# A change to a kernel

A Trainium2 kernel in raw Bass. Each change is traced through the code before it is run; then its result is given, and at the end why.

## The inputs

From the reference program:

~~~python
D_MODEL = 2048
BATCH = 1
SEQ = 256
DEPTH = 1
GLA_HEADS = 4
GLA_DK = D_MODEL // 2 // GLA_HEADS
GLA_DV = D_MODEL // GLA_HEADS
GLA_KEY_WIDTH = GLA_HEADS * GLA_DK
GLA_VAL_WIDTH = GLA_HEADS * GLA_DV
GLA_LOW_RANK = 16
GLA_TAU = 16.0
GLA_CHUNK = 64
GLA_NORM_EPS = 1e-5
LRU_WIDTH = D_MODEL
LRU_BLOCKS = 8
LRU_BLOCK = LRU_WIDTH // LRU_BLOCKS
LRU_C = 8.0
CONV_WIDTH = 4
D_FF = -(-8 * D_MODEL // (3 * 256)) * 256
N_BRANCHES = 2
DEEPNORM_ALPHA = (2 * DEPTH) ** 0.25
DEEPNORM_BETA = (8 * DEPTH) ** -0.25
LN_EPS = 1e-5
SPLIT_SIZES = (GLA_KEY_WIDTH, GLA_KEY_WIDTH, GLA_VAL_WIDTH, GLA_VAL_WIDTH, GLA_LOW_RANK,
               LRU_WIDTH, LRU_WIDTH, N_BRANCHES * D_MODEL)
SPLIT_POINTS = [sum(SPLIT_SIZES[:i + 1]) for i in range(len(SPLIT_SIZES) - 1)]
IN_COLS = sum(SPLIT_SIZES)
kernel_name = "hybrid_gla_rglru_deepnorm"
~~~

The reference program's inputs, by name, type and shape:

~~~text
x: float32 [1, 256, 2048]
w_in: float32 [1, 2048, 14352]
gla_w_alpha: float32 [1, 16, 1024]
gla_b_alpha: float32 [1, 1024]
gla_norm_g: float32 [1, 512]
gla_w_o: float32 [1, 2048, 2048]
conv_w: float32 [1, 4, 2048]
conv_b: float32 [1, 2048]
lru_w_a: float32 [1, 8, 256, 256]
lru_b_a: float32 [1, 2048]
lru_w_x: float32 [1, 8, 256, 256]
lru_b_x: float32 [1, 2048]
lru_lambda: float32 [1, 2048]
rnn_w_o: float32 [1, 2048, 2048]
w_out: float32 [1, 2048, 2048]
ln1_g: float32 [1, 2048]
ln1_b: float32 [1, 2048]
w_gate_up: float32 [1, 2048, 11264]
w_down: float32 [1, 5632, 2048]
ln2_g: float32 [1, 2048]
ln2_b: float32 [1, 2048]
~~~

## The kernel

This version passes the check below. Parts that the changes do not touch are left out, as marked.

~~~python
from contextlib import ExitStack
import numpy as np
import concourse.bass as bass
# ... lines 4 to 9 stand in the diff
D = 2048
T = 256
TT = T // P
KT = D // P
HEADS = 4
DK = 256
# ... lines 16 to 18 left out
RANK = 16
TAU = 16.0
LRU_C = 8.0
CONV = 4
FF = 5632
# ... lines 24 to 33 left out
RING = 4
SLOTS = 8
GROUP = 256
N_RX, N_LG, N_HEAD, N_B, N_A, N_OUT, N_FFN, N_DOWN = 4, 1, 16, 8, 8, 4, FF // GROUP, FF // P // 4
# ... lines 38 to 41 left out
I_A = I_B + N_B
I_OUT = I_A + N_A
# ... lines 44 to 47 left out
G_HEAD = G_RX + 2 * N_RX
G_B = G_HEAD + 6 * HEADS
G_A = G_B + 2 * N_B
# ... lines 51 to 53 left out
_at = 0
for _name, _n in (("conv_w", CONV * KT), ("conv_b", KT), ("b_a", KT), ("b_x", KT), ("lambda", KT),
                  ("b_alpha", HEADS * DK // P), ("norm_g", DV // P), ("ln1_g", KT), ("ln1_b", KT)):
# ... lines 57 to 62 stand in the diff
    def __init__(self, eng, sem, trip=0, per=0):
        self.eng, self.sem, self.base, self.n, self.per = eng, sem, trip * per, 0, per
    def step(self, instruction):
        instruction.then_inc(self.sem, 1)
        self.n += 1
    def wait(self):
        self.eng.wait_ge(self.sem, self.base + self.n)
    def end(self):
        assert self.n == self.per, (self.n, self.per)
def build(nc, x, w_in, w_alpha, w_o, lru_w, rnn_o, w_out, w_gu, w_down, params, ln1_g, ln1_b, ln2_g, ln2_b, out):
    with ExitStack() as ctx:
        def sb(name, shape, dt=F32, stack=ctx):
            return stack.enter_context(nc.sbuf_tensor(name, shape, dt))
        def sem(name):
            return ctx.enter_context(nc.semaphore(name))
        raw = sb("raw", [P, RING, PIECE])
        w_hi = sb("w_hi", [P, RING, PIECE], F32R)
        w_lo = sb("w_lo", [P, RING, PIECE], F32R)
        x_t = sb("x_t", [P, KT, 2 * T], F32R)
# ... lines 82 to 87 stand in the diff
            lr_raw = sb("lr_raw", [P, KT, P], stack=st)
            lr_hi = sb("lr_hi", [P, KT, P], F32R, stack=st)
            lr_lo = sb("lr_lo", [P, KT, P], F32R, stack=st)
            x_in = sb("x_in", [P, TT, D], stack=st)
        with ExitStack() as st:
            gates_pre = sb("gates_pre", [P, KT, 2 * T], stack=st)
        with ExitStack() as st:
            h_ff = sb("h_ff", [P, FF // P, T], stack=st)
            tok_g1 = sb("tok_g1", [P, D], stack=st)
            tok_b1 = sb("tok_b1", [P, D], stack=st)
        o_t = sb("o_t", [P, KT, 2 * T], F32R)
        b_t = sb("b_t", [P, KT, 2 * T], F32R)
        with ExitStack() as st:
            merged = sb("merged", [P, KT, T], stack=st)
            yb = sb("yb", [P, 2, T], stack=st)
            stage = sb("stage", [P, 4, 2 * T], F32R, stack=st)
            res = sb("res", [P, TT, D], stack=st)
            ln_t = sb("ln_t", [P, 2, 4, P], stack=st)
            stats = sb("stats", [P, TT, 4, 6], stack=st)
            mv = sb("mv", [P, TT, 4], stack=st)
        with ExitStack() as st:
            rx_pad = sb("rx_pad", [P, 2, 2, T + CONV - 1], stack=st)
# ... lines 110 to 127 stand in the diff
        e_pos = sb("e_pos", [P, 2, T])
        e_neg = sb("e_neg", [P, 2, T])
        qk_dec = sb("qk_dec", [P, 2, 2, T])
        k_end = sb("k_end", [P, 2, T])
        k_end_t = sb("k_end_t", [P, TT, DK])
# ... lines 133 to 135 left out
        o_sq = ri[:, :, :].rearrange("p a (b t) -> p a b t", b=4)
        o_g = qk_dec[:, :, :, :].rearrange("p a b t -> p (a b) t")
        raw_landed = [sem(f"raw_landed{s}") for s in range(RING)]
# ... lines 139 to 145 stand in the diff
        lam_exp = sem("lam_exp")
        dve_pro, dve_rx, dve_head, dve_ln = sem("dve_pro"), sem("dve_rx"), sem("dve_head"), sem("dve_ln")
        lam_pre = sem("lam_pre")
# ... lines 149 to 157 stand in the diff
        v_out, chunk_done, state_ready, o_done = sem("v_out"), sem("chunk_done"), sem("state_ready"), sem("o_done")
        sq_ready, ms_done, og_ready, og_hi, og_lo = (
            sem("sq_ready"), sem("ms_done"), sem("og_ready"), sem("og_hi"), sem("og_lo"))
        act_ready, b_ready, b_hi, b_lo = sem("act_ready"), sem("b_ready"), sem("b_hi"), sem("b_lo")
        gated, merged_ready, ff_ready = sem("gated"), sem("merged_ready"), sem("ff_ready")
        stage_hi, stage_ready = sem("stage_hi"), sem("stage_ready")
        res_landed, tok_landed, z_ready, mv_ready, z_norm = (
            sem("res_landed"), sem("tok_landed"), sem("z_ready"), sem("mv_ready"), sem("z_norm"))
        ln_turned, ln_out, ln_hi, ln_lo = sem("ln_turned"), sem("ln_out"), sem("ln_hi"), sem("ln_lo")
# ... lines 167 to 172 stand in the diff
            return par[:, bass.ds(PAR[name] + i, n)]
        block = ctx.enter_context(nc.Block())
        @block.sync
        def _(sp):
            w_in_v = w_in.rearrange("(k p) c -> p k c", p=P)
            for c in range(4):
                sp.dma_start(x_in[:, :, c * 512:(c + 1) * 512],
                             x[:, c * 512:(c + 1) * 512].rearrange("(t p) d -> p t d", p=P)).then_inc(x_landed[c], 16)
            sp.dma_start(par[:, :], params).then_inc(par_landed, 16)
            def load(it, p, source, first=False):
                if not first:
                    sp.wait_ge(lo_ready, SLOTS * it + p - RING + 1)
# ... lines 185 to 188 left out
                sp.dma_start(dst, source).then_inc(raw_landed[s], 16)
            def columns(w, it, half, col, first=False):
                for q in range(4):
                    load(it, 4 * half + q, w[:, 4 * q:4 * q + 4, bass.ds(col, GROUP)], first)
# ... lines 193 to 199 stand in the diff
                columns(w_in_v, j + I_RX, 1, rx(j, 1))
            for p in range(SLOTS):
                load(I_LG, p, lru_w[p])
            w_v = w_in.rearrange("(q k p) c -> q p k c", p=P, k=2)
            with sp.Fori(0, HEADS) as j:
                it = 4 * j + I_HEAD
                columns(w_in_v, it, 0, COL_Q + DK * j)
                columns(w_in_v, it, 1, COL_K + DK * j)
                for p in range(SLOTS):
                    load(it + 1, p, w_v[p, :, :, bass.ds(COL_V + DV * j, DV)])
                columns(w_in_v, it + 2, 0, COL_G + DV * j)
                columns(w_in_v, it + 2, 1, COL_G + DV * j + GROUP)
                columns(w_in_v, it + 3, 0, COL_RY + 2 * GROUP * j)
# ... lines 213 to 225 stand in the diff
                    load(j + I_OUT, p, w_rows[bass.ds(4 * j + p // 2, 1), p % 2].rearrange("a p c -> (a p) c"))
            w_gu_v = w_gu.rearrange("(k p) c -> p k c", p=P)
            with sp.Fori(0, N_FFN) as j:
                columns(w_gu_v, j + I_FFN, 0, GROUP * j)
                columns(w_gu_v, j + I_FFN, 1, FF + GROUP * j)
            w_rows2 = w_down.rearrange("(k p) (h c) -> k h p c", p=P, c=PIECE)
            with sp.Fori(0, N_DOWN) as j:
                for p in range(SLOTS):
                    load(j + I_DOWN, p, w_rows2[bass.ds(4 * j + p // 2, 1), p % 2].rearrange("a p c -> (a p) c"))
            sp.wait_ge(pool_res, TT)
            sp.dma_start(tok_g1[:, :], ln2_g.to_broadcast([P, D])).then_inc(ln2_landed, 16)
            sp.dma_start(tok_b1[:, :], ln2_b.to_broadcast([P, D])).then_inc(ln2_landed, 16)
            for tt in range(TT):
                for ready, part in ((out_ready, slice(0, LN_DVE)), (out_ready_pool, slice(LN_DVE, D))):
                    sp.wait_ge(ready, tt + 1)
                    sp.dma_start(out[tt * P:(tt + 1) * P, part], res[:, tt, part]).then_inc(stored, 16)
            sp.wait_ge(stored, 16 * 2 * TT)
        @block.tensor
        def _(pe):
            def mm(o, w, m, start, stop):
                return nc.tensor.matmul(o, w, m, start=start, stop=stop)
            def arrived(it, p):
                pe.wait_ge(lo_ready, SLOTS * it + p + 1)
# ... lines 249 to 255 left out
            def piece(it, p, moving, banks):
# ... lines 257 to 263 left out
                last.then_inc(piece_done, 1)
            def group(it, half, moving, g, after=()):
                if g is not None:
                    pe.wait_ge(group_read, g - 1)
                for q in range(4):
                    piece(it, 4 * half + q, moving, 2 * half)
                    if q < len(after) and after[q]:
                        after[q]()
            def token_tile(p, at, act, banks, n_of, first, last):
                s = p % RING
                for tt in range(TT):
                    hi, lo = act[:, tt * P:(tt + 1) * P], act[:, T + tt * P:T + (tt + 1) * P]
                    for n in range(n_of):
                        bank = banks(tt, n)
                        m = slice(at + n * 512, at + (n + 1) * 512)
                        mm(psum[:, bank, :], hi, w_hi[:, s, m], first, False)
                        mm(psum[:, bank, :], hi, w_lo[:, s, m], False, False)
                        r = mm(psum[:, bank, :], lo, w_hi[:, s, m], False, last)
                return r
            pe.sem_inc(ms_done, FREE)
            pe.wait_ge(consts, 2)
            for q in range(KT // 2):
                if q % 2 == 0:
                    pe.wait_ge(x_landed[q // 2], 16)
                for k in range(2):
                    for tt in range(TT):
# ... lines 290 to 303 left out
            for p in range(SLOTS):
                arrived(I_LG, p)
                s, base = p % RING, 4 * (p % 2)
                if p == 0:
                    pe.wait_ge(group_read, G_HEAD)
                if p == 1:
                    pe.wait_ge(lr_ready, 1)
                if p >= 2:
                    pe.wait_ge(lg_read, p - 1)
                pe.wait_ge(conv_lo, FREE + p + 1)
                for kt in range(2):
                    for g in range(4):
                        w = slice(kt * 512 + g * P, kt * 512 + (g + 1) * P)
                        last = tile_product(base + g, w_hi[:, s, w], w_lo[:, s, w], b_t[:, 2 * p + kt, :],
                                            kt == 0, kt == 1)
                last.then_inc(piece_done, 1)
            pe.wait_ge(lg_read, SLOTS)
# ... lines 321 to 327 stand in the diff
                    r.then_inc(alpha_done, 1)
                def keys_and_scores():
                    pe.wait_ge(dec_ready, FREE + 3 * j + 3)
                    pe.wait_ge(alpha_out, j + 1)
                    for tt in range(TT):
                        for c in range(2):
                            nc.tensor.transpose(psum[:, 4, tt * DK + c * P:tt * DK + (c + 1) * P],
# ... lines 335 to 342 left out
                def chunk(n):
# ... lines 344 to 349 left out
                    else:
                        pe.wait_ge(state_ready, FREE + 3 * j + n)
# ... lines 352 to 362 left out
                def mean_square():
# ... lines 364 to 369 left out
                group(it, 1, x_t, g + 1)
                for p in range(SLOTS):
                    arrived(it + 1, p)
                    if p == 0:
                        pe.wait_ge(og_ready, FREE + 2 * j)
                    for i in range(2):
# ... lines 376 to 392 stand in the diff
                    if p % 2 == 0:
                        pe.wait_ge(stage_ready, done + p // 2 + 1)
                    r = token_tile(p, 0, stage[:, p // 2, :], lambda tt, n: 4 * tt + 2 * (p % 2) + n, 2,
                                   first_it and p < 2, last_it and p >= SLOTS - 2)
                    r.then_inc(piece_done, 1)
            pe.wait_ge(group_read, G_FFN)
# ... lines 399 to 414 left out
            pe.wait_ge(group_read, G_END)
# ... lines 416 to 420 left out
        def _(act):
            A = nc.scalar.activation
            def split(it, p, ahead=RING):
                s = p % RING
                if ahead:
                    act.wait_ge(piece_done, SLOTS * it + p + 1)
                act.wait_ge(raw_landed[s], 32 * it + 16 * ((p + ahead) // RING + 1))
                A(w_hi[:, s, :], raw[:, s, :], ACT.Copy).then_inc(hi_ready, 1)
# ... lines 429 to 440 left out
            A(lamt[:, 1, :], lamt[:, 0, :], ACT.Exp, scale=-1.0).then_inc(lam_exp, 1)
            with act.Fori(0, N_RX) as j:
                for p in range(SLOTS):
                    split(j + I_RX, p)
                    if p % 4 == 3:
                        half = p // 4
                        copy_corr(half)
                        act.wait_ge(group_read, 2 * j + half + 1)
                        act.wait_ge(conv_lo, FREE + 2 * j + half)
                        for c in range(2):
                            t = 4 * j + 2 * half + c
                            r = A(conv_y[:, c, :], rx_pad[:, half, c, 0:T], ACT.Identity,
                                  bias=pcol("conv_b", t), scale=pcol("conv_w", t))
                            r.then_inc(tap0, 1)
                    if p in (5, 7):
                        half = p // 7
                        act.wait_ge(conv_out, 2 * j + half + 1)
                        A(b_t[:, bass.ds(4 * j + 2 * half, 2), 0:T], conv_y[:, :, :], ACT.Copy).then_inc(conv_hi, 1)
            act.wait_ge(lr_done, 1)
            A(corr[0:RANK, 0, :], psum[0:RANK, 4, T:2 * T], ACT.Copy).then_inc(lr_corr, 1)
            for p in range(SLOTS):
                split(I_LG, p)
                if p == 0:
                    act.wait_ge(lr_ready, 1)
                act.wait_ge(lg_read, p)
# ... lines 466 to 508 stand in the diff
                        A(e_neg[:, :, :], bc[:, :, :], ACT.Exp, scale=-1.0 / TAU).then_inc(e_neg_ready, 1)
                    if p == 1:
# ... lines 511 to 527 stand in the diff
                    if p % 4 == 3:
                        half = p // 4
                        copy_corr(half)
                        act.wait_ge(group_read, 6 * j + G_HEAD + 3 + half)
                        if half == 0:
# ... lines 533 to 569 stand in the diff
            def token_major(it, j, source, last_it):
                for p in range(SLOTS):
                    if not (last_it and p >= SLOTS - RING and source is h_ff):
                        split(it, p)
                    if p % 2 == 1 and not last_it:
                        m = p // 2
                        act.wait_ge(piece_done, SLOTS * it + p + 1)
# ... lines 577 to 580 left out
            for tt in range(TT):
                act.wait_ge(ln_inv, tt + 1)
                A(mv[:, tt, 2:3], mv[:, tt, 2:3], ACT.Sqrt).then_inc(ln_root, 1)
                act.wait_ge(mv_ready, tt + 1)
                A(res[:, tt, :], res[:, tt, :], ACT.Identity, bias=mv[:, tt, 3:4], scale=mv[:, tt, 2:3])\
                    .then_inc(z_norm, 1)
            for n in range(8):
# ... lines 588 to 593 stand in the diff
                    if p == 3:
                        copy_corr(0)
                        act.wait_ge(group_read, 2 * j + G_FFN + 1)
                        act.wait_ge(ff_ready, FREE + j)
                        A(yb[:, :, :], gsum[:, :, :], ACT.Silu).then_inc(act_ready, 1)
                    if p == 7:
                        copy_corr(1)
            act.wait_ge(ff_ready, FREE + N_FFN)
# ... lines 602 to 606 left out
            for tt in range(TT):
                act.wait_ge(ln_inv, TT + tt + 1)
                A(mv[:, tt, 2:3], mv[:, tt, 2:3], ACT.Sqrt).then_inc(ln_root, 1)
# ... lines 610 to 613 left out
        def _(dve):
            tt_op, ts_op, stt = nc.vector.tensor_tensor, nc.vector.tensor_scalar, nc.vector.scalar_tensor_tensor
            def split(it, p, ahead=RING):
                s = p % RING
                dve.wait_ge(hi_ready, SLOTS * it + p + ahead + 1)
                tt_op(w_lo[:, s, :], raw[:, s, :], w_hi[:, s, :].bitcast(F32), ALU.subtract).then_inc(lo_ready, 1)
            def group_sum(to, half, g):
                dve.wait_ge(corr_out, g + 1)
# ... lines 622 to 628 stand in the diff
            pro.step(nc.vector.memset(one_col[:, :], 1.0))
            for q in range(KT // 2):
                dve.wait_ge(x_hi_out, q + 1)
                tt_op(x_t[:, 2 * q:2 * q + 2, T:2 * T], psum[:, q, :].rearrange("p (k t) -> p k t", k=2),
                      x_t[:, 2 * q:2 * q + 2, 0:T].bitcast(F32), ALU.subtract).then_inc(x_lo_out, 1)
# ... lines 634 to 636 left out
            tt_op(lr_lo[:, :, :], lr_raw[:, :, :], lr_hi[:, :, :].bitcast(F32), ALU.subtract).then_inc(lr_lo_ready, 1)
            dve.wait_ge(par_landed, 16)
            lam = pcol("lambda", 0, KT)
            stt(lamt[:, 0, :], lam, -1.0, lam, ALU.mult, ALU.max).then_inc(lam_pre, 1)
# ... lines 641 to 643 left out
            pro.wait()
            pro.step(nc.vector.reciprocal(s_, s_))
            pro.wait()
            pro.step(tt_op(s_, s_, y, ALU.mult))
            pro.wait()
            pro.step(tt_op(z_, s_, s_, ALU.mult))
            pro.step(nc.vector.memset(acc, 1.0 / (2 * LOG1P_TERMS - 1)))
            for n in range(LOG1P_TERMS - 2, -1, -1):
                pro.wait()
                pro.step(tt_op(acc, acc, z_, ALU.mult))
                pro.wait()
# ... lines 655 to 663 left out
            per = 2 * 2 * (CONV - 2)
            with dve.Fori(0, N_RX) as j:
                own = Steps(dve, dve_rx, j, per)
                for p in range(SLOTS):
                    split(j + I_RX, p)
                    if p % 4 == 3:
# ... lines 670 to 672 left out
                        tt_op(rx_pad[:, half, :, CONV - 1:], psum[:, 2 * half:2 * half + 2, 0:T],
                              corr[:, 2 * half:2 * half + 2, :], ALU.add).then_inc(group_read, 1)
                        for k in range(1, CONV):
                            if k == 1:
                                dve.wait_ge(tap0, 2 * b + 2)
                            else:
                                own.wait()
# ... lines 680 to 692 left out
            tt_op(lr_t[:, :], psum[0:RANK, 4, 0:T], corr[0:RANK, 0, :], ALU.add).then_inc(lr_ready, 1)
            for p in range(SLOTS):
                split(I_LG, p)
                dve.wait_ge(lg_corr, p + 1)
                for g, name in enumerate(("b_a", "b_x")):
                    for c in range(2):
                        t = 2 * p + c
# ... lines 700 to 729 stand in the diff
                        dve.wait_ge(dec_ready, FREE + 3 * j)
                        for c in range(2):
                            own.step(ts_op(e_pos[:, c, :], psum[:, 4, c * T:(c + 1) * T], pcol("b_alpha", 2 * j + c), None,
                                           ALU.add))
                        own.wait()
                        stt(e_neg[:, :, :], e_pos[:, :, :], -1.0, e_pos[:, :, :], ALU.mult, ALU.max).then_inc(alpha_out, 1)
                    if p == 2:
# ... lines 737 to 742 stand in the diff
                        dve.wait_ge(mask_ready, 1)
                        dve.wait_ge(k_diff, FREE + j)
# ... lines 745 to 758 stand in the diff
                        dve.wait_ge(e_pos_ready, j + 1)
                        dve.wait_ge(group_read, g + 2)
                        dve.wait_ge(og_lo, FREE + j)
                        stt(qk_dec[:, 0, :, :], q_h[:, :, :], DK ** -0.5, e_pos[:, :, :], ALU.mult, ALU.mult)\
                            .then_inc(dec_ready, 1)
                        dve.wait_ge(e_neg_ready, j + 1)
                        tt_op(qk_dec[:, 1, :, :], k_h[:, :, :], e_neg[:, :, :], ALU.mult).then_inc(dec_ready, 1)
# ... lines 766 to 777 stand in the diff
                        dve.wait_ge(state_ready, FREE + 3 * j + n)
                        for c in range(2):
                            if n == 0:
                                r = nc.vector.tensor_copy(state[:, c, :], psum[:, 6 + c, :])
                            else:
                                at = n * CHUNK + CHUNK - 1
# ... lines 784 to 805 stand in the diff
                                      rstd[:, tt:tt + 1, :].to_broadcast([P, 4, P]), ALU.mult)
                            r.then_inc(o_done, 1)
                        dve.wait_ge(o_done, FREE + 2 * j + 2)
                        dve.wait_ge(act_ready, 4 * j + 2)
                        for b in range(4):
# ... lines 811 to 817 stand in the diff
                            .then_inc(og_lo, 1)
                    if p % 4 == 3:
                        half = p // 4
                        dve.wait_ge(act_ready, 4 * j + 2 + half)
# ... lines 822 to 828 stand in the diff
                        tile = bass.ds(4 * j + 2 * half, 2)
                        tt_op(b_t[:, tile, T:2 * T], gsum[:, :, :], b_t[:, tile, 0:T].bitcast(F32), ALU.subtract)\
                            .then_inc(b_lo, 1)
                own.end()
            dve.wait_ge(b_lo, FREE + 2 * HEADS)
            for k, base in enumerate((I_B, I_A)):
                gb = G_B + 2 * k * N_B
                with dve.Fori(0, N_B) as j:
                    for p in range(SLOTS):
# ... lines 838 to 846 stand in the diff
                            if k == 0:
                                tt_op(to, gsum[:, :, :], yb[:, :, :], ALU.mult).then_inc(merged_ready, 1)
                            else:
                                tt_op(yb[:, :, :], gsum[:, :, :], yb[:, :, :], ALU.mult).then_inc(gated, 1)
                                dve.wait_ge(gated, j + 1)
                                tt_op(to, to, yb[:, :, :], ALU.add).then_inc(merged_ready, 1)
# ... lines 853 to 864 left out
            def norm_stats(n, tt, end):
                own = Steps(dve, dve_ln)
                own.n = n
                for b in range(4):
                    dve.wait_ge(piece_done, SLOTS * end - 1 + b // 2)
# ... lines 870 to 911 left out
            with dve.Fori(0, N_FFN) as j:
                for p in range(SLOTS):
# ... lines 914 to 917 left out
                    if p == 7:
# ... lines 919 to 921 left out
                        tt_op(h_ff[:, bass.ds(2 * j, 2), :], gsum[:, :, :], yb[:, :, :], ALU.mult)\
                            .then_inc(ff_ready, 1)
            dve.wait_ge(ff_ready, FREE + N_FFN)
# ... lines 925 to 934 left out
            for tt in range(TT):
                dve.wait_ge(z_norm, TT + tt + 1)
                o = res[:, tt, 0:LN_DVE]
                tt_op(o, o, tok_g1[:, 0:LN_DVE], ALU.mult).then_inc(scaled, 1)
                dve.wait_ge(scaled, tt + 1)
                tt_op(o, o, tok_b1[:, 0:LN_DVE], ALU.add).then_inc(out_ready, 1)
        @block.gpsimd
        def _(pool):
            pool.memset(ident[:, :], 0.0).then_inc(pool_set, 1)
            pool.memset(ones_dv[:, :], 1.0 / DV).then_inc(consts, 1)
            pool.memset(chunk_mask[:, :], 1.0).then_inc(pool_set, 1)
            pool.wait_ge(pool_set, 2)
# ... lines 947 to 957 stand in the diff
                    pool.affine_select(out=s, in_=s, compare_op=ALU.is_ge, fill=0.0, base=0,
                                       pattern=[[0, TT], [1, CHUNK]], channel_multiplier=-1).then_inc(sc_masked, 1)
            pool.wait_ge(tok_landed, 32)
            pool.wait_ge(ln_turned, 8)
            for tt in range(TT):
                z = res[:, tt, :]
                pool.tensor_tensor(z, z, tok_g1[:, :], ALU.mult).then_inc(res_step, 1)
                pool.wait_ge(res_step, 2 * tt + 1)
                pool.tensor_tensor(z, z, tok_b1[:, :], ALU.add).then_inc(res_step, 1)
                pool.wait_ge(res_step, 2 * tt + 2)
                pool.tensor_scalar(z, z, ALPHA, None, ALU.mult).then_inc(pool_res, 1)
            pool.wait_ge(ln2_landed, 32)
            for tt in range(TT):
                pool.wait_ge(z_norm, TT + tt + 1)
                o = res[:, tt, LN_DVE:D]
                pool.tensor_tensor(o, o, tok_g1[:, LN_DVE:D], ALU.mult).then_inc(res_step, 1)
                pool.wait_ge(res_step, 2 * TT + tt + 1)
                pool.tensor_tensor(o, o, tok_b1[:, LN_DVE:D], ALU.add).then_inc(out_ready_pool, 1)
# ... lines 976 to 1000 left out
~~~

## The check

Each version is built for the chip and then run in the instruction-level simulator with its race detector on. The run must end, and the outputs must be finite and agree with the reference within bounds. A version can fail by a data race, a semaphore race, a deadlock, NaN or inf, wrong values, a read of memory that it has not written, or a refusal by the build. The simulator fills memory that was never written with NaN and refuses most reads of bytes that still belong to an earlier tile.

## Change 1, to the kernel above

~~~diff
--- before.py
+++ after.py
@@ -4,6 +4,7 @@
 from concourse import mybir
 F32 = mybir.dt.float32
 F32R = mybir.dt.float32r
+BF16 = mybir.dt.bfloat16
 ALU = mybir.AluOpType
 ACT = mybir.ActivationFunctionType
 P = 128
@@ -57,6 +58,7 @@
     PAR[_name] = _at
     _at += _n
 N_PAR = _at
+GATE_MIN = 87.5
 FREE = 1
 LOG1P_TERMS = 9
 class Steps:
@@ -82,6 +84,8 @@
         par = sb("par", [P, N_PAR])
         ident = sb("ident", [P, P])
         corr = sb("corr", [P, 4, T])
+        one_col = sb("one_col", [P, 1])
+        scratch = sb("scratch", [P, 2])
         gsum = sb("gsum", [P, 2, T])
         psum = ctx.enter_context(nc.psum_tensor("psum", [P, 8, 2 * T], F32))
         with ExitStack() as st:
@@ -110,18 +114,16 @@
             conv_y = sb("conv_y", [P, 2, T], stack=st)
         v_h = sb("v_h", [P, TT, DV])
         state = sb("state", [P, 2, DV])
-        alpha_w = sb("alpha_w", [RANK, HEADS * DK])
         alpha_cur = sb("alpha_cur", [RANK, DK])
         lr_t = sb("lr_t", [RANK, T])
         lru_c = sb("lru_c", [P, KT])
         lamt = sb("lamt", [P, 4, KT])
         ri = sb("ri", [P, 2, 2 * T])
-        lru_a = sb("lru_a", [P, 2, T])
-        lru_m = sb("lru_m", [P, 2, T])
+        lru_a = sb("lru_a", [P, 4, T])
+        lru_m = sb("lru_m", [P, 4, T])
         h_lru = sb("h_lru", [P, 4, T])
         ones_dv = sb("ones_dv", [P, P])
-        one_col = sb("one_col", [P, 1])
-        chunk_mask = sb("chunk_mask", [P, 2 * T])
+        chunk_mask = sb("chunk_mask", [P, 2 * T], BF16)
         q_h = sb("q_h", [P, 2, T])
         k_h = sb("k_h", [P, 2, T])
         bc = sb("bc", [P, 2, T])
@@ -139,7 +141,7 @@
         hi_ready, lo_ready, piece_done = sem("hi_ready"), sem("lo_ready"), sem("piece_done")
         corr_out, group_read = sem("corr_out"), sem("group_read")
         x_landed = [sem(f"x_landed{c}") for c in range(4)]
-        par_landed, lrw_landed, alphaw_landed = sem("par_landed"), sem("lrw_landed"), sem("alphaw_landed")
+        par_landed, lrw_landed, alpha_landed = sem("par_landed"), sem("lrw_landed"), sem("alpha_landed")
         consts, x_turned, x_hi_out, x_lo_out = sem("consts"), sem("x_turned"), sem("x_hi_out"), sem("x_lo_out")
         lr_hi_ready, lr_lo_ready, lr_done, lr_corr, lr_ready = (
             sem("lr_hi_ready"), sem("lr_lo_ready"), sem("lr_done"), sem("lr_corr"), sem("lr_ready"))
@@ -149,9 +151,11 @@
         conv_out, conv_hi, conv_lo = sem("conv_out"), sem("conv_hi"), sem("conv_lo")
         tap0 = sem("tap0")
         lg_corr, lg_read = sem("lg_corr"), sem("lg_read")
-        alpha_staged, alpha_done, alpha_out, ls_exp, ls_ln, bc_ready = (
-            sem("alpha_staged"), sem("alpha_done"), sem("alpha_out"), sem("ls_exp"), sem("ls_ln"), sem("bc_ready"))
-        gates_sig, decay_exp, decay_sq, h_ready = sem("gates_sig"), sem("decay_exp"), sem("decay_sq"), sem("h_ready")
+        alpha_done, alpha_out, ls_exp, ls_ln, bc_ready = (
+            sem("alpha_done"), sem("alpha_out"), sem("ls_exp"), sem("ls_ln"), sem("bc_ready"))
+        gates_kept = sem("gates_kept")
+        gates_e, gates_ready, ix_ready = sem("gates_e"), sem("gates_ready"), sem("ix_ready")
+        decay_exp, decay_sq, h_ready = sem("decay_exp"), sem("decay_sq"), sem("h_ready")
         e_pos_ready, e_neg_ready, k_diff, e_end_ready, dec_ready = (
             sem("e_pos_ready"), sem("e_neg_ready"), sem("k_diff"), sem("e_end_ready"), sem("dec_ready"))
         kt_done, kt_out, sc_out, sc_masked = sem("kt_done"), sem("kt_out"), sem("sc_out"), sem("sc_masked")
@@ -167,6 +171,7 @@
         pool_res, res_step, ln2_landed = sem("pool_res"), sem("res_step"), sem("ln2_landed")
         scaled, out_ready, out_ready_pool, stored = sem("scaled"), sem("out_ready"), sem("out_ready_pool"), sem("stored")
         gap_ready, gap_root, rms_inv, rms_root = sem("gap_ready"), sem("gap_root"), sem("rms_inv"), sem("rms_root")
+        table_ready = sem("table_ready")
         ln_inv, ln_root = sem("ln_inv"), sem("ln_root")
         pool_set, mask_ready = sem("pool_set"), sem("mask_ready")
         def pcol(name, i, n=1):
@@ -193,7 +198,6 @@
             rx = lambda j, half: COL_RX + 2 * GROUP * j + GROUP * half
             columns(w_in_v, 0, 0, rx(0, 0), first=True)
             sp.dma_start(lr_raw[:, :, :], w_in_v[:, :, COL_LR:COL_LR + P]).then_inc(lrw_landed, 16)
-            sp.dma_start(alpha_w[:, :], w_alpha).then_inc(alphaw_landed, 16)
             columns(w_in_v, 0, 1, rx(0, 1))
             with sp.Fori(1, N_RX) as j:
                 columns(w_in_v, j + I_RX, 0, rx(j, 0))
@@ -213,13 +217,9 @@
                 columns(w_in_v, it + 3, 1, COL_RY + 2 * GROUP * j + GROUP)
             for base, n, w, col in ((I_B, N_B, rnn_o, COL_GB), (I_A, N_A, w_o, COL_GA)):
                 w = w.rearrange("(k p) c -> p k c", p=P)
-                with sp.Fori(0, n) as j:
-                    columns(w, j + base, 0, GROUP * j)
-                    columns(w_in_v, j + base, 1, col + GROUP * j)
-            sp.wait_ge(piece_done, SLOTS * I_OUT)
-            sp.dma_start(res[:, :, :], x.rearrange("(t p) d -> p t d", p=P)).then_inc(res_landed, 16)
-            sp.dma_start(tok_g1[:, :], ln1_g.to_broadcast([P, D])).then_inc(tok_landed, 16)
-            sp.dma_start(tok_b1[:, :], ln1_b.to_broadcast([P, D])).then_inc(tok_landed, 16)
+                with sp.Fori(base, base + n) as it:
+                    columns(w_in_v, it, 0, GROUP * it + (col - GROUP * base))
+                    columns(w, it, 1, GROUP * it - GROUP * base)
             w_rows = w_out.rearrange("(k p) (h c) -> k h p c", p=P, c=PIECE)
             with sp.Fori(0, N_OUT) as j:
                 for p in range(SLOTS):
@@ -321,7 +321,7 @@
             with pe.Fori(0, HEADS) as j:
                 it, g = 4 * j + I_HEAD, 6 * j + G_HEAD
                 def alpha():
-                    pe.wait_ge(alpha_staged, j + 1)
+                    pe.wait_ge(alpha_landed, 16 * j + 16)
                     pe.wait_ge(o_done, FREE + 2 * j)
                     for c in range(2):
                         r = mm(psum[:, 4, c * T:(c + 1) * T], alpha_cur[:, c * P:(c + 1) * P], lr_t[:, :], True, True)
@@ -376,17 +376,17 @@
                         r = token_tile(p, i * DV, x_t[:, 2 * p + i, :], lambda tt, n: 6 + tt, 1,
                                        p == 0 and i == 0, p == SLOTS - 1 and i == 1)
                     r.then_inc(piece_done, 1)
-                    if p == 5:
+                    if p == 4:
                         keys_and_scores()
                 group(it + 2, 0, x_t, g + 2, (None, lambda: chunk(0), None, lambda: chunk(1)))
                 group(it + 2, 1, x_t, g + 3, (None, lambda: chunk(2), None, lambda: chunk(3)))
-                group(it + 3, 0, x_t, g + 4, (None, None, mean_square))
+                group(it + 3, 0, x_t, g + 4, (None, mean_square))
                 group(it + 3, 1, x_t, g + 5)
-            pe.wait_ge(b_lo, FREE + 2 * HEADS)
             for base, gb, n, act in ((I_B, G_B, N_B, b_t), (I_A, G_A, N_A, o_t)):
                 with pe.Fori(0, n) as j:
-                    group(j + base, 0, act, 2 * j + gb)
-                    group(j + base, 1, x_t, 2 * j + gb + 1)
+                    group(j + base, 0, x_t, 2 * j + gb)
+                    pe.wait_ge(b_lo, FREE + 2 * HEADS)
+                    group(j + base, 1, act, 2 * j + gb + 1)
             def token_major(it, done, last_it, first_it):
                 for p in range(SLOTS):
                     arrived(it, p)
@@ -466,43 +466,42 @@
                 A(corr[:, :, :], psum[:, 4 * (p % 2):4 * (p % 2) + 4, T:2 * T], ACT.Copy).then_inc(lg_corr, 1)
             with act.Fori(0, HEADS) as j:
                 it = 4 * j + I_HEAD
-                def gates(m):
-                    t = 4 * j + 2 * m
-                    act.wait_ge(lg_read, SLOTS)
+                def gates_exp(m):
+                    act.wait_ge(gates_kept, SLOTS)
                     if m == 0:
                         act.wait_ge(ms_done, FREE + j)
                     else:
-                        act.wait_ge(h_ready, FREE + 2 * j + 1)
-                    A(ri[:, :, :], gates_pre[:, bass.ds(t, 2), :], ACT.Sigmoid).then_inc(gates_sig, 1)
+                        act.wait_ge(ix_ready, 2 * j + 1)
+                    A(ri[:, :, :], gates_pre[:, bass.ds(4 * j + 2 * m, 2), :], ACT.Exp, scale=-1.0)\
+                        .then_inc(gates_e, 1)
                 def decays(m):
-                    act.wait_ge(gates_sig, 2 * j + m + 1)
-                    act.wait_ge(h_ready, FREE + 2 * j + m)
+                    act.wait_ge(gates_ready, 2 * j + m + 1)
+                    act.wait_ge(h_ready, FREE + j)
                     for f, to in ((ACT.Exp, lru_a), (ACT.Tanh, lru_m)):
                         for c in range(2):
                             scale = lru_c[:, bass.ds(4 * j + 2 * m + c, 1)]
-                            A(to[:, c, :], ri[:, c, 0:T], f, scale=scale).then_inc(decay_exp, 1)
+                            A(to[:, 2 * m + c, :], ri[:, c, 0:T], f, scale=scale).then_inc(decay_exp, 1)
                     act.wait_ge(decay_exp, 8 * j + 4 * m + 4)
-                    A(ri[:, :, 0:T], lru_a[:, :, :], ACT.Square).then_inc(decay_sq, 1)
-                def gap_sqrt(m):
-                    act.wait_ge(gap_ready, 2 * j + m + 1)
-                    A(lru_m[:, :, :], lru_m[:, :, :], ACT.Sqrt, scale=-1.0).then_inc(gap_root, 1)
+                    A(ri[:, :, 0:T], lru_a[:, 2 * m:2 * m + 2, :], ACT.Square).then_inc(decay_sq, 1)
                 for p in range(SLOTS):
                     split(it, p)
                     if p == 0:
-                        gates(0)
+                        gates_exp(0)
                     if p == 1:
                         decays(0)
                     if p == 2:
                         act.wait_ge(alpha_out, j + 1)
                         A(e_neg[:, :, :], e_neg[:, :, :], ACT.Exp, scale=-1.0).then_inc(ls_exp, 1)
-                        act.wait_ge(ls_exp, j + 1)
-                        A(e_neg[:, :, :], e_neg[:, :, :], ACT.Ln, bias=one_col[:, 0:1]).then_inc(ls_ln, 1)
                     if p % 4 == 3:
                         copy_corr(p // 4)
                     if p == 3:
-                        gap_sqrt(0)
-                for p in range(SLOTS):
-                    split(it + 1, p)
+                        gates_exp(1)
+                    if p == 5:
+                        decays(1)
+                    if p == 6:
+                        act.wait_ge(ls_exp, j + 1)
+                        A(e_neg[:, :, :], e_neg[:, :, :], ACT.Ln, bias=one_col[:, 0:1]).then_inc(ls_ln, 1)
+                for p in range(SLOTS):
                     if p == 0:
                         act.wait_ge(bc_ready, j + 1)
                         A(e_pos[:, :, :], bc[:, :, :], ACT.Exp, scale=1.0 / TAU).then_inc(e_pos_ready, 1)
@@ -511,17 +510,16 @@
                         act.wait_ge(k_diff, FREE + j + 1)
                         A(k_end[:, :, :], k_end[:, :, :], ACT.Exp, scale=-1.0 / TAU).then_inc(e_end_ready, 1)
                     if p == 3:
-                        gates(1)
-                    if p == 4:
-                        decays(1)
+                        act.wait_ge(gap_ready, 2 * j + 2)
+                        A(lru_m[:, :, :], lru_m[:, :, :], ACT.Sqrt, scale=-1.0).then_inc(gap_root, 1)
+                    split(it + 1, p)
                     if p == 6:
-                        gap_sqrt(1)
-                    if p == 7:
                         act.wait_ge(kt_done, j + 1)
                         A(scores[:, :, :], psum[:, 5, 0:2 * CHUNK].rearrange("p (t i) -> p t i", t=TT), ACT.Copy)\
                             .then_inc(sc_out, 1)
                         A(k_end_t[:, :, :], psum[:, 4, :].rearrange("p (t c) -> p t c", t=TT), ACT.Copy)\
                             .then_inc(kt_out, 1)
+                    if p == 7:
                         A(v_h[:, :, :], psum[:, 6:8, :], ACT.Copy).then_inc(v_out, 1)
                 for p in range(SLOTS):
                     split(it + 2, p)
@@ -533,37 +531,42 @@
                             act.wait_ge(og_ready, FREE + 2 * j)
                         A(silu_g[:, 2 * half:2 * half + 2, :], gsum[:, :, :], ACT.Silu).then_inc(act_ready, 1)
                 for p in range(SLOTS):
-                    if p == 6:
+                    if p == 5:
                         act.wait_ge(og_ready, FREE + 2 * j + 2)
                     split(it + 3, p)
                     if p == 0:
                         act.wait_ge(chunk_done, 4 * j + 4)
-                        act.wait_ge(h_ready, FREE + 2 * j + 2)
+                        act.wait_ge(h_ready, FREE + j + 1)
                         A(o_sq, psum[:, 4:6, :].rearrange("p t (b i) -> p t b i", b=4), ACT.Square).then_inc(sq_ready, 1)
-                    if p == 4:
+                    if p == 2:
                         act.wait_ge(rms_inv, j + 1)
                         A(rstd[:, :, :], rstd[:, :, :], ACT.Sqrt).then_inc(rms_root, 1)
-                    if p == 6:
+                    if p == 5:
                         A(o_t[:, bass.ds(4 * j, 4), 0:T], o_g, ACT.Copy).then_inc(og_hi, 1)
                     if p % 4 == 3:
                         half = p // 4
                         copy_corr(half)
                         act.wait_ge(group_read, 6 * j + G_HEAD + 5 + half)
                         A(gsum[:, :, :], gsum[:, :, :], ACT.Gelu_apprx_tanh).then_inc(act_ready, 1)
-                        act.wait_ge(b_ready, 2 * j + half + 1)
+                        act.wait_ge(b_ready, FREE + 2 * j + half + 1)
                         A(b_t[:, bass.ds(4 * j + 2 * half, 2), 0:T], gsum[:, :, :], ACT.Copy).then_inc(b_hi, 1)
             def stage_tile(m, source):
                 A(stage[:, m, 0:T], source, ACT.Copy).then_inc(stage_hi, 1)
+            A(scratch[:, 0:1], one_col[:, :], ACT.Sigmoid).then_inc(table_ready, 1)
             for k, base in enumerate((I_B, I_A)):
                 with act.Fori(0, N_B) as j:
                     for p in range(SLOTS):
                         split(j + base, p)
                         if p == 3:
                             copy_corr(0)
+                            act.wait_ge(group_read, 2 * j + G_B + 2 * k * N_B + 1)
+                            A(gsum[:, :, :], gsum[:, :, :], ACT.Sigmoid).then_inc(act_ready, 1)
                         if p == 7:
                             copy_corr(1)
-                            act.wait_ge(group_read, 2 * j + G_B + 2 * k * N_B + 2)
-                            A(gsum[:, :, :], gsum[:, :, :], ACT.Sigmoid).then_inc(act_ready, 1)
+            act.wait_ge(piece_done, SLOTS * I_OUT)
+            act.dma_start(res[:, :, :], x.rearrange("(t p) d -> p t d", p=P)).then_inc(res_landed, 16)
+            act.dma_start(tok_g1[:, :], ln1_g.to_broadcast([P, D])).then_inc(tok_landed, 16)
+            act.dma_start(tok_b1[:, :], ln1_b.to_broadcast([P, D])).then_inc(tok_landed, 16)
             act.wait_ge(merged_ready, FREE + 2 * N_B)
             for m in range(4):
                 stage_tile(m, merged[:, m, :])
@@ -588,6 +591,7 @@
                 tt, b = n // 4, n % 4
                 act.wait_ge(ln_out, n + 1)
                 A(x_t[:, 4 * b:4 * b + 4, tt * P:(tt + 1) * P], ln_t[:, n % 2, :, :], ACT.Copy).then_inc(ln_hi, 1)
+            A(scratch[:, 1:2], scratch[:, 0:1], ACT.Silu).then_inc(table_ready, 1)
             with act.Fori(0, N_FFN) as j:
                 for p in range(SLOTS):
                     split(j + I_FFN, p)
@@ -622,7 +626,7 @@
                 tt_op(to, psum[:, 2 * half:2 * half + 2, 0:T], corr[:, 2 * half:2 * half + 2, :], ALU.add)\
                     .then_inc(group_read, 1)
             for free in (state_ready, dec_ready, k_diff, o_done, og_ready, h_ready, b_lo, conv_lo, merged_ready,
-                         ff_ready, og_lo):
+                         ff_ready, og_lo, b_ready):
                 dve.sem_inc(free, FREE)
             pro = Steps(dve, dve_pro)
             pro.step(nc.vector.memset(rx_pad[:, :, :, 0:CONV - 1], 0.0))
@@ -700,30 +704,38 @@
                         r = stt(gates_pre[:, t, g * T:(g + 1) * T], psum[:, 4 * (p % 2) + 2 * g + c, 0:T],
                                 pcol(name, t), corr[:, 2 * g + c, :], ALU.add, ALU.add)
                 r.then_inc(lg_read, 1)
-            per = 2 * 3 + 2 + 1 + 1
+            per = 2 + 2 + 1 + 2 + 1 + 1
             with dve.Fori(0, HEADS) as j:
                 it, g = 4 * j + I_HEAD, 6 * j + G_HEAD
                 own = Steps(dve, dve_head, j, per)
+                def sigmoid(m):
+                    dve.wait_ge(gates_e, 2 * j + m + 1)
+                    own.step(ts_op(ri[:, :, :], ri[:, :, :], 1.0, None, ALU.add))
+                    own.wait()
+                    nc.vector.reciprocal(ri[:, :, :], ri[:, :, :]).then_inc(gates_ready, 1)
                 def lru_input(m):
-                    tile = bass.ds(4 * j + 2 * m, 2)
+                    tile, two = bass.ds(4 * j + 2 * m, 2), slice(2 * m, 2 * m + 2)
                     dve.wait_ge(decay_sq, 2 * j + m + 1)
-                    stt(lru_m[:, :, :], ri[:, :, 0:T], 1.0, lru_m[:, :, :], ALU.add, ALU.mult).then_inc(gap_ready, 1)
-                    dve.wait_ge(b_lo if m == 0 else h_ready, FREE + 2 * j + m)
-                    own.step(tt_op(gsum[:, :, :], b_t[:, tile, 0:T].bitcast(F32), b_t[:, tile, T:2 * T].bitcast(F32),
+                    stt(lru_m[:, two, :], ri[:, :, 0:T], 1.0, lru_m[:, two, :], ALU.add, ALU.mult)\
+                        .then_inc(gap_ready, 1)
+                    dve.wait_ge(b_ready, FREE + 2 * j)
+                    own.step(tt_op(h_lru[:, two, :], b_t[:, tile, 0:T].bitcast(F32), b_t[:, tile, T:2 * T].bitcast(F32),
                                    ALU.add))
                     own.wait()
-                    own.step(tt_op(gsum[:, :, :], gsum[:, :, :], ri[:, :, T:2 * T], ALU.mult))
-                def lru_scan(m):
-                    dve.wait_ge(gap_root, 2 * j + m + 1)
+                    tt_op(h_lru[:, two, :], h_lru[:, two, :], ri[:, :, T:2 * T], ALU.mult).then_inc(ix_ready, 1)
+                def lru_scan():
+                    dve.wait_ge(gap_root, j + 1)
+                    dve.wait_ge(ix_ready, 2 * j + 2)
+                    own.step(tt_op(h_lru[:, :, :], h_lru[:, :, :], lru_m[:, :, :], ALU.mult))
                     own.wait()
-                    own.step(tt_op(gsum[:, :, :], gsum[:, :, :], lru_m[:, :, :], ALU.mult))
-                    own.wait()
-                    for c in range(2):
-                        r = nc.vector.tensor_tensor_scan(h_lru[:, 2 * m + c, :], lru_a[:, c, :], gsum[:, c, :], 0.0,
+                    for c in range(4):
+                        r = nc.vector.tensor_tensor_scan(h_lru[:, c, :], lru_a[:, c, :], h_lru[:, c, :], 0.0,
                                                          ALU.mult, ALU.add)
                     r.then_inc(h_ready, 1)
                 for p in range(SLOTS):
                     split(it, p)
+                    if p == 0:
+                        sigmoid(0)
                     if p == 1:
                         dve.wait_ge(alpha_done, j + 1)
                         dve.wait_ge(state_ready, FREE + 3 * j)
@@ -737,6 +749,11 @@
                         lru_input(0)
                     if p == 3:
                         group_sum(q_h[:, :, :], 0, g)
+                        sigmoid(1)
+                    if p == 6:
+                        lru_input(1)
+                    if p == 7:
+                        group_sum(k_h[:, :, :], 1, g + 1)
                         dve.wait_ge(ls_ln, j + 1)
                         own.step(stt(e_pos[:, :, :], e_pos[:, :, :], 0.0, e_neg[:, :, :], ALU.min, ALU.subtract))
                         own.wait()
@@ -745,14 +762,10 @@
                         nc.vector.tensor_tensor_scan(bc[:, :, :].rearrange("p c t -> p (c t)"), chunk_mask[:, :],
                                                      e_pos[:, :, :].rearrange("p c t -> p (c t)"), 0.0,
                                                      ALU.mult, ALU.add).then_inc(bc_ready, 1)
-                    if p == 4:
-                        lru_scan(0)
                         dve.wait_ge(bc_ready, j + 1)
                         v = lambda t: t[:, :, :].rearrange("p c (n t) -> p (c n) t", t=CHUNK)
                         tt_op(v(k_end), v(bc), v(bc)[:, :, CHUNK - 1:CHUNK].to_broadcast([P, 2 * NCHUNK, CHUNK]),
                               ALU.subtract).then_inc(k_diff, 1)
-                    if p == 7:
-                        group_sum(k_h[:, :, :], 1, g + 1)
                 for p in range(SLOTS):
                     split(it + 1, p)
                     if p == 1:
@@ -766,12 +779,9 @@
                     if p == 2:
                         dve.wait_ge(e_end_ready, j + 1)
                         tt_op(k_end[:, :, :], k_h[:, :, :], k_end[:, :, :], ALU.mult).then_inc(dec_ready, 1)
-                    if p == 5:
-                        lru_input(1)
-                    if p == 7:
-                        lru_scan(1)
-                for p in range(SLOTS):
-                    split(it + 2, p)
+                    if p == 4:
+                        lru_scan()
+                for p in range(SLOTS):
                     if p in (2, 4, 6):
                         n = p // 2 - 1
                         dve.wait_ge(chunk_done, 4 * j + n + 1)
@@ -784,22 +794,23 @@
                                 r = stt(state[:, c, :], state[:, c, :], e_pos[:, c, at:at + 1], psum[:, 6 + c, :],
                                         ALU.mult, ALU.add)
                         r.then_inc(state_ready, 1)
+                    split(it + 2, p)
                     if p % 4 == 3:
                         half = p // 4
                         if half == 0:
-                            dve.wait_ge(h_ready, FREE + 2 * j + 2)
+                            dve.wait_ge(b_lo, FREE + 2 * j)
                         else:
                             dve.wait_ge(act_ready, 4 * j + 1)
                         group_sum(gsum[:, :, :], half, g + 2 + half)
                 for p in range(SLOTS):
                     split(it + 3, p)
-                    if p == 3:
+                    if p == 2:
                         dve.wait_ge(ms_done, FREE + j + 1)
                         own.step(ts_op(rstd[:, :, :], psum[:, 6, 0:T].rearrange("p (t i) -> p t i", t=TT), EPS, None,
                                        ALU.add))
                         own.wait()
                         nc.vector.reciprocal(rstd[:, :, :], rstd[:, :, :]).then_inc(rms_inv, 1)
-                    if p == 5:
+                    if p == 4:
                         dve.wait_ge(rms_root, j + 1)
                         for tt in range(TT):
                             r = tt_op(o_g[:, :, tt * P:(tt + 1) * P], psum[:, 4 + tt, :].rearrange("p (b i) -> p b i", b=4),
@@ -811,7 +822,7 @@
                             r = stt(o_g[:, b, :], o_g[:, b, :], pcol("norm_g", b), silu_g[:, b, :], ALU.mult, ALU.mult)
                             if b % 2:
                                 r.then_inc(og_ready, 1)
-                    if p == 7:
+                    if p == 6:
                         dve.wait_ge(og_hi, j + 1)
                         tile = bass.ds(4 * j, 4)
                         tt_op(o_t[:, tile, T:2 * T], o_g, o_t[:, tile, 0:T].bitcast(F32), ALU.subtract)\
@@ -822,7 +833,7 @@
                         dve.wait_ge(b_lo, FREE + 2 * j + half)
                         group_sum(gsum[:, :, :], half, g + 4 + half)
                         dve.wait_ge(act_ready, 4 * j + 3 + half)
-                        dve.wait_ge(h_ready, FREE + 2 * j + 2)
+                        dve.wait_ge(h_ready, FREE + j + 1)
                         tt_op(gsum[:, :, :], gsum[:, :, :], h_lru[:, 2 * half:2 * half + 2, :], ALU.mult)\
                             .then_inc(b_ready, 1)
                         dve.wait_ge(b_hi, 2 * j + half + 1)
@@ -838,9 +849,9 @@
                         split(j + base, p)
                         if p == 3:
                             dve.wait_ge(merged_ready, FREE + j + k * N_B)
-                            group_sum(yb[:, :, :], 0, 2 * j + gb)
+                            group_sum(gsum[:, :, :], 0, 2 * j + gb)
                         if p == 7:
-                            group_sum(gsum[:, :, :], 1, 2 * j + gb + 1)
+                            group_sum(yb[:, :, :], 1, 2 * j + gb + 1)
                             dve.wait_ge(group_read, 2 * j + gb + 2)
                             dve.wait_ge(act_ready, j + 4 * HEADS + k * N_B + 1)
                             to = merged[:, bass.ds(2 * j, 2), :]
@@ -947,11 +958,14 @@
             pool.affine_select(out=ident[:, :], in_=ident[:, :], compare_op=ALU.not_equal, fill=1.0, base=0,
                                pattern=[[-1, P]], channel_multiplier=1).then_inc(consts, 1)
             pool.memset(chunk_mask[:, :].rearrange("p (n t) -> p n t", t=CHUNK)[:, :, 0:1], 0.0).then_inc(mask_ready, 1)
-            pool.wait_ge(alphaw_landed, 16)
+            for p in range(SLOTS):
+                pool.wait_ge(lg_read, p + 1)
+                z = gates_pre[:, 2 * p:2 * p + 2, :]
+                pool.tensor_scalar(z, z, -GATE_MIN, None, ALU.max).then_inc(gates_kept, 1)
             for j in range(HEADS):
-                if j:
+                if j > 0:
                     pool.wait_ge(alpha_done, j)
-                pool.tensor_copy(alpha_cur[:, :], alpha_w[:, DK * j:DK * (j + 1)]).then_inc(alpha_staged, 1)
+                pool.dma_start(alpha_cur[:, :], w_alpha[:, DK * j:DK * (j + 1)]).then_inc(alpha_landed, 16)
                 pool.wait_ge(sc_out, j + 1)
                 for half in range(2):
                     s = scores[CHUNK * half:CHUNK * (half + 1), :, :]
~~~

### Trace

1. Hunks in order.
 - Names: `BF16`, `GATE_MIN`. `one_col` moves to the permanent area and `scratch` [P,2] is new.
 - `alpha_w` goes. `lru_a`, `lru_m` grow to four tiles. `chunk_mask` becomes bf16.
 - Semaphores: `alpha_landed`, `gates_kept`, `gates_e`, `gates_ready`, `ix_ready`, `table_ready` are added; `alphaw_landed`, `alpha_staged`, `gates_sig` go.
 - SP: no alpha load, swapped halves for I_B/I_A, and the res/tok DMAs move to ACT.
 - PE: alpha waits on a DMA, `keys_and_scores` at p==4, `mean_square` after piece 1, gate columns first.
 - ACT: Exp instead of Sigmoid for the gates, one Sqrt per head, moved splits, table preloads.
 - DVE: `sigmoid`, new `lru_input`/`lru_scan`, `b_ready` seeded, moved blocks, `gsum`/`yb` swapped.
 - Pool: clamps `gates_pre` and loads `alpha_cur` by DMA.

2. Space. Per partition, `alpha_w` gives back 4096 bytes and the mask 1024; `lru_a` and `lru_m` take 2048 each. The total does not grow beyond a few bytes of `scratch`.
 The inner stacks reuse bytes: `rx_pad` (4144) and `conv_y` (2048) take 6192, within `v_h` plus `state` (8192). Removing `alpha_w` after them exposes nothing to the convolution phase.
 `merged`, `yb`, `stage`, `res` lie over head tensors. `merged` and `yb` are written by DVE after the heads, behind PE pieces of I_B. The `res` load waits for `piece_done` SLOTS*I_OUT. PE passed `b_lo` FREE+8 before that, and `b_lo` follows every head use on DVE and ACT. Closed.

3. Alpha. Pool, j=0: the DMA fills `alpha_cur` [16,256], +16; PE waits 16. For j=1 Pool waits `alpha_done` 1, so the old matmuls are finished, and PE waits 32. At j=3 the values are 3 and 64. Only one such DMA is in flight, so the Trainium skill's warning in "DMA: Bandwidth & Descriptors" about two DMAs sharing a semaphore does not bite. Source and destination are both [16,256].

4. Clamp. `lg_read` reaches p+1 once all four writes of tiles 2p, 2p+1 are done; Pool then clamps those tiles, in SBUF. ACT waits `gates_kept` 8. DVE writes later tiles meanwhile, which are disjoint. Could Exp overflow? exp(87.5) is about 1e38, below 3.4e38; plus 1 and reciprocal stay finite.

5. The gate chain for j=0. ACT p0 Exp gives `gates_e` 1; DVE p0 `sigmoid(0)` adds 1, waits its own step, then reciprocal gives `gates_ready` 1. ACT p1 makes `decay_exp` 4 and `decay_sq` 1. DVE p2 gives `gap_ready` 1 and `ix_ready` 1. ACT p3 waits `ix_ready` 1, Exp, `gates_e` 2. DVE p3 gives `gates_ready` 2. ACT p5 gives `decay_exp` 8, `decay_sq` 2. DVE p6 gives `gap_ready` 2, `ix_ready` 2. ACT's Sqrt in the next group needs 2, and DVE's scan needs `gap_root` 1.
 Each wait looks back to something earlier in the other engine's order, so there is no cycle. For j=3 the waits are 7 and 8 and match.

6. Is `ri` overwritten too soon? `gates_exp(1)` waits `ix_ready`, issued on DVE after the `gap_ready` read of the square half. `gates_exp(0)` of j=1 waits `ms_done` FREE+1, after PE read `o_sq`, which aliases `ri`. `o_sq` itself waits `h_ready` FREE+j+1, after both input multiplies. Closed.

7. `lru_a`/`lru_m` reuse: `decays` waits `h_ready` FREE+j, the previous head's scan. `h_lru` reuse: `lru_input` waits `b_ready` FREE+2j, the last multiply reading it; the seed is in the `sem_inc` list, and ACT's wait became FREE+2j+half+1. The scan writes `h_lru` over its own second input at equal positions, so each element is read before it is replaced.

8. `Steps` count: sigmoid 2, lru_input 2, scan 1, alpha 2, e_pos 1, rstd 1, in all 9. `per = 2 + 2 + 1 + 2 + 1 + 1` is 9.

9. Moved ACT/DVE work in it, it+1. ACT p6 Ln waits `ls_exp`; DVE p7 waits `ls_ln`, after ACT's copy_corr path needs nothing from it. DVE then issues `bc_ready` and `k_diff`. ACT it+1 p0 waits `bc_ready` before its split; DVE reached that with pieces ACT had split during it. ACT p1 gives `e_end_ready`; DVE p2 gives the third `dec_ready`; PE waits it after piece 4, whose low half came from DVE `split(it+1,0)`. No blocked loop.

10. State updates before the split. DVE p2 needs chunk 0, placed after piece 1 of it+2. DVE p4 needs chunk 1 (after piece 3), and chunk 1 needs the p2 state. DVE p6 needs chunk 2 after piece 5, whose low half came from `split(it+2,1)`. All are available.

11. it+3. Square comes after ACT's split 0; `mean_square` follows PE piece 1; DVE p2 waits `ms_done`, and PE needs nothing from DVE p2 for piece 2. ACT p2 waits `rms_inv`, DVE p4 waits `rms_root`, ACT p5 waits `og_ready`, DVE p6 waits `og_hi`. Bank 6 was last read by state n=2, which chunk 3 had waited for. The `o_t` reader is covered, since `og_lo` at p6 precedes the final `b_lo` on DVE.

12. `gsum` and the branches. At it+2 half 0 DVE waits `b_lo` FREE+2j, after ACT's `b_hi` read. In I_B, `gsum` now holds gate columns (SP loads `w_in_v` into half 0: GROUP*it + col − GROUP*base equals col + GROUP*j). ACT applies Sigmoid after `group_read` 2j+G_B+1; DVE waits `act_ready`, multiplies by `yb`, and refills `gsum` only after `merged_ready`. The swap is consistent in SP, PE, ACT and DVE.

13. `scratch`. Silu reads column 0, written by ACT with no wait on `table_ready`. Is it unordered? The write precedes ACT's I_B Sigmoids on a queue the Trainium skill's PSUM page calls strict FIFO; DVE waits `act_ready` from them, and ACT then waits `merged_ready` FREE+16. The code signals several writes by the last one's increment in the same way (`lg_read`). That closes it as an ordered read.

14. bf16 mask: both memsets are on Pool, with the `pool_set` wait between them, and DVE waits `mask_ready`. 0 and 1 are exact, and the Vector engine computes in fp32. A bf16 first input beside an fp32 second is the least documented operand; the Trainium skill does not forbid it, and the output is fp32.

15. ACT's res and tok DMAs carry the old counts (16 and 32). `tok_g1` lies over `b_t` bytes, last read in I_B, before the waited `piece_done`. ACT has already split its share of I_A, so PE can reach that count.

16. Weighing: no fault is established. The riskiest new access is Exp into `ri` for m=1 while DVE still uses m=0, closed by `act.wait_ge(ix_ready, 2 * j + 1)`. Remaining doubt sits on the `scratch` read and the mixed-dtype scan. The forecast is a pass.

Verdict before the run: it passes the check (chance of passing: 86 in 100).

### Result

The version passed the check.

## Why change 1 passed

A near version produced NaN or inf:

~~~text
NonfiniteError: dt.float32@gates_pre_set:R[Activation_tmp_3590][[8192, 128], [1, 1024]]_acted has 47575 nonfinite elements, 36.296844482421875%
~~~

From that version to this one (the hunks that bear on the fault; 4 others are left out):

~~~diff
--- before.py
+++ after.py
@@ -59,4 +59,5 @@
     _at += _n
 N_PAR = _at
+GATE_MIN = 87.5
 FREE = 1
 LOG1P_TERMS = 9
@@ -153,4 +154,5 @@
         alpha_done, alpha_out, ls_exp, ls_ln, bc_ready = (
             sem("alpha_done"), sem("alpha_out"), sem("ls_exp"), sem("ls_ln"), sem("bc_ready"))
+        gates_kept = sem("gates_kept")
         gates_e, gates_ready, ix_ready = sem("gates_e"), sem("gates_ready"), sem("ix_ready")
         decay_exp, decay_sq, h_ready = sem("decay_exp"), sem("decay_sq"), sem("h_ready")
@@ -470,5 +468,5 @@
                 it = 4 * j + I_HEAD
                 def gates_exp(m):
-                    act.wait_ge(lg_read, SLOTS)
+                    act.wait_ge(gates_kept, SLOTS)
                     if m == 0:
                         act.wait_ge(ms_done, FREE + j)
@@ -961,5 +959,12 @@
                                pattern=[[-1, P]], channel_multiplier=1).then_inc(consts, 1)
             pool.memset(chunk_mask[:, :].rearrange("p (n t) -> p n t", t=CHUNK)[:, :, 0:1], 0.0).then_inc(mask_ready, 1)
+            for p in range(SLOTS):
+                pool.wait_ge(lg_read, p + 1)
+                z = gates_pre[:, 2 * p:2 * p + 2, :]
+                pool.tensor_scalar(z, z, -GATE_MIN, None, ALU.max).then_inc(gates_kept, 1)
             for j in range(HEADS):
+                if j > 0:
+                    pool.wait_ge(alpha_done, j)
+                pool.dma_start(alpha_cur[:, :], w_alpha[:, DK * j:DK * (j + 1)]).then_inc(alpha_landed, 16)
                 pool.wait_ge(sc_out, j + 1)
                 for half in range(2):
~~~

The riskiest edit replaces `ACT.Sigmoid` on `gates_pre` by an explicit Exp with `scale=-1.0`, followed by an add of 1.0 and `reciprocal`. A strongly negative pre-activation then gives a huge exponential: fp32 overflows once the argument passes about 88.7.

The passing version has Pool run `pool.tensor_scalar(z, z, -GATE_MIN, None, ALU.max)` with `GATE_MIN = 87.5`. The largest Exp result is therefore about 1.0e38, below the fp32 limit of about 3.4e38. ACT cannot read early: each clamp waits `lg_read` p + 1 and increments `gates_kept`, and `gates_exp` waits `act.wait_ge(gates_kept, SLOTS)`, all eight. Clamped gates come out near 1e-38, effectively zero.

The near version waited `lg_read` where this one waits `gates_kept`, and had no clamp. Its message names an Activation on `gates_pre` with pattern `[[8192, 128], [1, 1024]]`: 128 × 1024 = 131072 elements, the two tiles that one `gates_exp` reads. Of these, 47575, or 36.297%, were non-finite. That fits Exp overflow, and the clamp lines are the difference that answers it; the alpha-load lines printed there do not touch these values, and the 4 hunks left out cannot be judged here.

The deciding rule is the check's demand for finite values, shown by the message; the range is fp32 arithmetic. Whether infinity would have ended as a harmless zero after `reciprocal` on a chip was not run.

The trace in hindsight. The forecast was right. Step 4 decided it: it asked "Could Exp overflow?" and closed it with the clamp bound and the `gates_kept` 8 wait. Step 16 ranked the reuse of `ri` above this, though the near run shows overflow was the live risk.



Recounted: nine `Steps` per head, 4144 + 2048 = 6192 bytes, and final waits of 7 and 8 at j = 3 all hold.

Step 10's chunk bodies are partly left out and step 11's `mean_square` body wholly, so those closings rest partly on unseen lines. In the simulator, the pass settles step 13's `scratch` read and step 14's mixed bf16 and fp32 scan; it settles neither for the chip.

To carry over. When a built-in sigmoid is replaced by Exp, add and reciprocal, check that the Exp argument is bounded below fp32 overflow (about 88.7), and that the Exp waits for every clamp that bounds it.
